# A change to a kernel

A Trainium2 kernel in raw Bass for eight cores. Each change is traced through the code before it is run; then its result is given, and at the end why.

## The inputs

From the reference program:

~~~python
D_MODEL = 1024
BATCH = 2
SEQ = 8192
DEPTH = 1
HEAD_DIM = 64
N_Q_HEADS = D_MODEL // HEAD_DIM
N_KV_HEADS = N_Q_HEADS // 8
GROUP = N_Q_HEADS // N_KV_HEADS
WINDOW = 128
BLOCK = 128
ATTN_WIDTH = N_Q_HEADS * HEAD_DIM
KV_WIDTH = N_KV_HEADS * HEAD_DIM
CONV_WIDTH = D_MODEL
CONV_K = 3
N_BRANCH = 2
D_FF = -(-8 * D_MODEL // (3 * 256)) * 256
IN_WIDTH = ATTN_WIDTH + 2 * KV_WIDTH + 3 * CONV_WIDTH + N_BRANCH * D_MODEL
N_MOD = 6
EPS = 1e-6
kernel_name = "hybrid_swa_sink_shortconv_gated_merge_adaln_block"
def setup_inputs(seed: int = 0) -> dict:
    key = jax.random.key(seed)
    ks = jax.random.split(key, 16)
    f32 = jnp.float32
    nrm = lambda k, shape, s: jax.random.normal(k, shape, f32) * s
    return {
        "x": nrm(ks[0], (BATCH, SEQ, D_MODEL), 1.0),
        "c": nrm(ks[1], (BATCH, D_MODEL), 1.0),
        "w_ada": nrm(ks[2], (DEPTH, D_MODEL, N_MOD * D_MODEL), D_MODEL ** -0.5),
        "b_ada": nrm(ks[3], (DEPTH, N_MOD * D_MODEL), 0.02),
        "g_mix": 1.0 + nrm(ks[4], (DEPTH, D_MODEL), 0.02),
        "w_in": nrm(ks[5], (DEPTH, D_MODEL, IN_WIDTH), D_MODEL ** -0.5),
        "b_in": nrm(ks[6], (DEPTH, IN_WIDTH), 0.02),
        "sinks": nrm(ks[7], (DEPTH, N_Q_HEADS), 0.5),
        "conv_w": nrm(ks[8], (DEPTH, CONV_K, CONV_WIDTH), CONV_K ** -0.5),
        "w_out": nrm(ks[9], (DEPTH, D_MODEL, D_MODEL), D_MODEL ** -0.5),
        "g_ffn": 1.0 + nrm(ks[10], (DEPTH, D_MODEL), 0.02),
        "w_ffn_in": nrm(ks[11], (DEPTH, D_MODEL, 2 * D_FF), D_MODEL ** -0.5),
        "w_ffn_out": nrm(ks[12], (DEPTH, D_FF, D_MODEL), D_FF ** -0.5),
        "g_final": 1.0 + nrm(ks[13], (D_MODEL,), 0.02),
    }
~~~

## The kernel

This version passes the check below. Parts that the changes do not touch are left out, as marked.

~~~python
import contextlib
import numpy as np
import concourse.bass as bass
import concourse.mybir as mybir
from concourse.bass_utils import run_bass_kernel_spmd
F32 = mybir.dt.float32
BF16 = mybir.dt.bfloat16
AF = mybir.ActivationFunctionType
ALU = mybir.AluOpType
AX = mybir.AxisListType
D = 1024
NT = 2048
NTH = NT + 128
DFF = 2816
NFC = 22
FGROUPS = [list(range(0, 8)), list(range(8, 15)), list(range(15, 22))]
NZ = 50
EPS = 1e-6
NCORES = 8
CW = 410
NCST = 163
class Op:
    __slots__ = ("eng", "fns", "deps", "cost", "prio", "dma", "nbytes", "idx", "sem", "value", "need",
                 "start", "end", "clock", "left", "users", "lat")
class Prog:
    ENGS = ("pe", "act", "dve", "pool", "sp")
    WINDOW = 0.25
    def __init__(self):
        self.ops = []
        self.segs = {}
        self.prio = 0.0
        self.sem_prev = {}
        self.last = {}
# ... lines 34 to 76 left out
    def op(self, eng, fns, reads=(), writes=(), cost=0.3, dma=None, nbytes=0, prio=None, after=(), lat=0.0):
        o = Op()
        o.eng, o.cost, o.dma, o.nbytes, o.lat = eng, cost, dma, nbytes, lat
        o.fns = fns if isinstance(fns, list) else [fns]
        o.idx = len(self.ops)
        o.prio = self.prio if prio is None else prio
        o.deps = {}
        o.need = False
        for iv in reads:
            for s in self._touch(*iv):
                if s[2] is not None:
                    o.deps[s[2].idx] = "raw"
                s[3].append(o)
        for iv in writes:
            for s in self._touch(*iv):
                if s[2] is not None:
                    o.deps.setdefault(s[2].idx, "waw")
                for rd in s[3]:
                    if rd is not o:
                        o.deps.setdefault(rd.idx, "war")
                s[2] = o
                s[3] = []
        for p in after:
            o.deps.setdefault(p.idx, "raw")
        if dma is not None:
            if dma in self.sem_prev:
                o.deps[self.sem_prev[dma].idx] = "raw"
            self.sem_prev[dma] = o
        o.deps.pop(o.idx, None)
        self.last[eng] = o
        self.ops.append(o)
        return o
    def schedule(self):
# ... lines 110 to 125 left out
        while done < len(ops):
# ... lines 127 to 133 left out
            e = first[1]
            lim = first[0] + (0.0 if e == "pe" else self.WINDOW)
            best = None
            for o in ready[e]:
# ... lines 138 to 156 left out
            for u in o.users:
                kind = u.deps[o.idx]
                if u.eng == e and o.dma is None:
                    r = o.end if (e == "pe" or kind == "war") else o.end + 0.06
                else:
                    r = o.end + (0.25 if e == "pe" else 0.12)
                u.value = None
                if u.left == len(u.deps):
# ... lines 165 to 171 left out
    def link(self):
        ops = self.ops
        for o in ops:
            for d, kind in o.deps.items():
                p = ops[d]
                if p.dma is None and o.dma is None and p.eng == o.eng and (p.eng == "pe" or kind == "war"):
                    continue
                p.need = True
        cnt = {e: 0 for e in self.ENGS}
        dcnt = {}
# ... lines 182 to 196 left out
        while len(placed) < total:
            moved = False
            for e in self.ENGS:
                while ptr[e] < len(self.order[e]):
# ... lines 201 to 205 left out
                    for d, kind in o.deps.items():
                        p = ops[d]
                        if p.dma is None and o.dma is None and p.eng == e and (e == "pe" or kind == "war"):
                            continue
                        need.append(p)
# ... lines 211 to 223 left out
                    ptr[e] += 1
                    moved = True
            if not moved:
                raise RuntimeError("the order cannot run")
        self.waits = waits
    def replay(self, eng, engine, sems):
        for o in self.order[eng]:
            for s, v in self.waits[o.idx].items():
                engine.wait_ge(sems[s], v)
            ins = None
            for fn in o.fns:
                ins = fn(engine)
            if o.dma is not None:
                ins.then_inc(sems[o.dma], 16)
            elif o.need:
                ins.then_inc(sems[eng], 1)
class Buf:
    def __init__(self, nc, name, offset, n, dt):
        self.t = nc.alloc_sbuf_tensor_at(name, [128, n], dt, offset=offset)
        self.at, self.n = offset, n
        self.es = 4 if dt == F32 else 2
    def __getitem__(self, ab):
        a, b = ab
        return self.t[:, a:b]
    def iv(self, a=0, b=None):
        b = self.n if b is None else b
        return ("s", self.at + a * self.es, self.at + b * self.es)
def act_us(n, ptr=1):
    return 0.17 + 0.09 * ptr + n * 0.000833
def dve_us(n, rate=1.0, psum=False):
    return (0.21 if psum else 0.17) + n * 0.00104 / rate
def pool_us(n):
    return 0.15 + n * 0.0023
MM = 0.2158
def build_program():
    nc = bass.Bass("TRN2", target_bir_lowering=False)
    P = Prog()
    def din(name, shape):
        return nc.dram_tensor(name, list(shape), F32, kind="ExternalInput").ap()
    xt_d = din("xt", [4, 128, 4096])
    xtok_d = din("xtok", [4, 128, 4096])
    xhalo_d = din("xhalo", [128, 1024])
    cst_d = din("cst", [128, NCST])
    msk_d = din("msk", [128, 1024])
    wada_d = din("w_ada_l", [6, 128, 8192])
    win_d = din("w_in_l", [NZ, 128, 1024])
    wout_d = din("w_out_l", [8, 128, 1024])
    wfi_d = din("w_fi_l", [2 * NFC, 128, 1024])
    wfo_d = din("w_fo_l", [NFC, 128, 1024])
    mscr_d = nc.dram_tensor("mscr", [4, 4, 1024], F32, kind="Internal").ap()
    out_d = nc.dram_tensor("out", [4, 128, 4096], F32, kind="ExternalOutput").ap()
    base = 16512
    A_X = base
    A_H = A_X + 65536
    A_MG = A_H + 34816
    A_K = A_MG + 32768
    A_V = A_K + 4352
    A_WS = A_V + 4352
    A_AT = A_WS + 16384
    A_C = A_AT + 48384
    def buf(name, at, n, dt):
        return Buf(nc, name, at, n, dt)
    X = buf("xres", A_X, 16384, F32)
    H = buf("h", A_H, 8 * NTH, BF16)
    MG = buf("mg", A_MG, 16384, BF16)
    KT = buf("kT", A_K, NTH, BF16)
    VS = buf("vS", A_V, NTH, BF16)
    WS = buf("ws", A_WS, 8192, BF16)
    QT = buf("qT", A_AT, 2048, BF16)
    U = buf("u", A_AT + 4096, 2052, F32)
    CV = buf("cv", A_AT + 12320, 2048, F32)
    TA = buf("ta", A_AT + 20512, 2048, F32)
    CX = buf("cx", A_AT + 28704, 820, F32)
    TG = buf("tg", A_AT + 32000, 1024, F32)
    RD = buf("rden", A_AT + 36096, 512, F32)
    NR = buf("nrm", A_AT + 38144, 768, F32)
    PT = buf("pT", A_AT + 41216, 3072, BF16)
    VT = buf("vT", A_AT + 47360, 512, BF16)
    XH = buf("xh", A_AT, 1024, F32)
    XN0 = buf("xn0", A_AT + 12320, 4096, BF16)
    XNH = buf("xnH", A_AT + 20512, 1024, BF16)
    XN = buf("xn", A_MG + 4096, 4096, BF16)
    XN1 = buf("xn1", A_AT + 28704, 4096, BF16)
    WA = [buf("wadaA", A_MG, 8192, BF16), buf("wadaB", A_MG + 16384, 8192, BF16)]
    MROW = buf("mrow", A_X, 1024, F32)
    FS = buf("fws", A_AT + 12320, 8192, BF16)
    SQ = buf("sq", A_AT + 28704, 1536, F32)
    ACC = buf("acc", A_AT, 1024, F32)
    RS = buf("rs", A_AT + 4096, 2048, F32)
    SG = buf("sg", A_AT + 41216, 1536, BF16)
    FO = buf("fwo", A_WS, 8192, BF16)
    F2 = buf("fws2", A_K, 4096, BF16)
    F3 = buf("fws3", A_AT + 34848, 2048, BF16)
    at = A_C
    places = {}
    for name, n, dt in (("cst", NCST, F32), ("mask", 896, BF16), ("onesf", 128, F32), ("onesb", 64, BF16),
                        ("scf", 8, F32), ("scb", 8, BF16), ("screp", 256, BF16), ("esink", 8, F32), ("hb", NZ, F32),
                        ("modc", 48, F32), ("a1", 8, F32), ("a2", 8, F32), ("ga1", 8, F32), ("eps", 1, F32),
                        ("mc4", 128, F32), ("ss", 20, F32), ("rstd", 20, F32), ("ident", 128, BF16)):
        places[name] = buf(name, at, n, dt)
        at += (n * (4 if dt == F32 else 2) + 31) // 32 * 32
    assert at <= 229344, at
    CST, MASK, ONESF, ONESB = places["cst"], places["mask"], places["onesf"], places["onesb"]
    SCF, SCB, SCREP, ESINK, HB = places["scf"], places["scb"], places["screp"], places["esink"], places["hb"]
    MODC, A1, A2, GA1, EPSC, MC4 = places["modc"], places["a1"], places["a2"], places["ga1"], places["eps"], places["mc4"]
    SS, RSTD, IDENT = places["ss"], places["rstd"], places["ident"]
    O_C, O_BADA, O_GMIX, O_GFFN, O_GFIN, O_BIN, O_SINK, O_CONV, O_FLAG = 0, 8, 56, 64, 72, 80, 130, 138, 162
    def cst(o, n=1):
        return CST[o, o + n]
    cst_iv = CST.iv()
    es = contextlib.ExitStack()
    with es:
        psum = es.enter_context(nc.psum_tensor("psum", [128, 4096], F32))
        def bank(b, n=1):
            return psum[:, b * 512:(b + n) * 512]
        def pv_(b, n=1):
            return ("p", b, b + n)
        banks = [0, 1, 2, 3]
        rot = [0]
        def nb():
            rot[0] += 1
            return banks[rot[0] % len(banks)]
        def h_iv(col, n):
            return [H.iv(k * NTH + col, k * NTH + col + n) for k in range(8)]
        def hk(k, col, n):
            return H[k * NTH + col, k * NTH + col + n]
        h3 = H.t[:].rearrange("p (k t) -> p k t", k=8)
        P.prio = 0
        P.op("sp", lambda e: e.dma_start(out=CST.t[:], in_=cst_d), writes=[cst_iv], dma="d_cst", cost=0.1, nbytes=83000)
        P.op("pool", lambda e: e.dma_start(out=IDENT.t[:], in_=msk_d[:, 896:1024]), writes=[IDENT.iv()], dma="d_id", cost=0.6, nbytes=65536)
        def load_x(tt, src, after=(), only=None):
            last = None
            for q in range(2) if only is None else (only,):
                a = tt * 4096 + q * 2048
                last = P.op("sp", lambda e, a=a, q=q: e.dma_start(out=X[a, a + 2048], in_=src[tt, :, q * 2048:(q + 1) * 2048]),
                     writes=[X.iv(a, a + 2048)], dma=f"d_x{tt}{q}", cost=0.1, nbytes=1048576, after=after)
            return last
        load_x(0, xtok_d)
        P.op("sp", lambda e: e.dma_start(out=XH.t[:], in_=xhalo_d), writes=[XH.iv()], dma="d_xh", cost=0.1, nbytes=524288)
        load_x(1, xtok_d)
        def load_wada(v, st, parts=4, after=(), only=None):
            w = 8192 // parts
            out = []
            for q in range(parts) if only is None else (only,):
                out.append(P.op("pool", lambda e, q=q: e.dma_start(out=st[q * w, (q + 1) * w], in_=wada_d[v, :, q * w:(q + 1) * w]),
                                writes=[st.iv(q * w, (q + 1) * w)], dma=f"d_wa{st.at}_{q}", cost=0.7, nbytes=4194304 // parts, after=after))
            return out
        load_wada(1, WA[0])
        wa_parts = load_wada(0, WA[1])
        zsrc = {}
        for zi in range(NZ):
            zsrc[zi] = (win_d, zi)
        for co in range(8):
            zsrc[NZ + co] = (wout_d, co)
        zloaded = set()
        def load_z(zi, after=()):
            if zi in zloaded or zi not in zsrc:
                return
            zloaded.add(zi)
            src, i = zsrc[zi]
            s = zi % 8
            P.op("pool", lambda e: e.dma_start(out=WS[s * 1024, (s + 1) * 1024], in_=src[i]),
                 writes=[WS.iv(s * 1024, (s + 1) * 1024)], dma=f"d_ws{s}", cost=0.6, nbytes=524288, after=after)
        for zi in range(8):
            load_z(zi)
        P.op("pool", lambda e: e.dma_start(out=MASK.t[:], in_=msk_d[:, 0:896]), writes=[MASK.iv()], dma="d_msk", cost=0.6, nbytes=458752)
        x2 = load_x(2, xtok_d, after=(P.sem_prev["d_ws4"],))
        load_x(3, xtok_d, after=(x2,))
        P.op("dve", lambda e: e.memset(EPSC.t[:], EPS), writes=[EPSC.iv()], cost=0.1)
        P.op("dve", lambda e: e.memset(ONESF.t[:], 1.0), writes=[ONESF.iv()], cost=0.2)
        P.op("dve", lambda e: e.memset(ONESB.t[:], 1.0), writes=[ONESB.iv()], cost=0.2)
        P.op("act", lambda e: e.activation(out=SCF.t[:], in_=cst(O_C, 8), func=AF.Silu), reads=[cst_iv], writes=[SCF.iv()], cost=1.5)
        P.op("dve", lambda e: e.tensor_copy(out=SCB.t[:], in_=SCF.t[:]), reads=[SCF.iv()], writes=[SCB.iv()], cost=0.17)
        P.op("dve", lambda e: e.tensor_copy(out=SCREP.t[:].rearrange("p (k n) -> p k n", k=8),
                                            in_=SCF.t[:].rearrange("p (k o) -> p k o", o=1).to_broadcast([128, 8, 32])),
             reads=[SCF.iv()], writes=[SCREP.iv()], cost=0.5)
        P.op("dve", lambda e: e.tensor_scalar(out=HB.t[:], in0=cst(O_BIN, NZ), scalar1=0.5, scalar2=None, op0=ALU.mult),
             reads=[cst_iv], writes=[HB.iv()], cost=0.2)
        P.op("act", lambda e: e.activation(out=ESINK.t[:], in_=cst(O_SINK, 8), func=AF.Exp), reads=[cst_iv], writes=[ESINK.iv()], cost=1.5)
        def rstd_of(total, n, sd, slack, b, in_psum):
            P.op("pe", [lambda e: e.matmul(bank(b)[:, 0:n], lhsT=ONESF.t[:], rhs=total[0][total[1], total[1] + n], start=True, stop=True)],
                 reads=[ONESF.iv(), total[0].iv(total[1], total[1] + n)], writes=[pv_(b)], cost=4 * n / 2400 + 0.2, lat=slack)
            d, o = sd
            P.op("act", lambda e: e.activation(out=d[o, o + n], in_=bank(b)[:, 0:n], func=AF.Sqrt, bias=EPSC.t[:], scale=1.0 / D),
                 reads=[pv_(b), EPSC.iv()], writes=[d.iv(o, o + n)], cost=act_us(n))
            P.op("dve", lambda e: e.reciprocal(out=bank(b)[:, 0:n] if in_psum else d[o + n, o + 2 * n], in_=d[o, o + n]),
                 reads=[d.iv(o, o + n)], writes=[pv_(b)] if in_psum else [d.iv(o + n, o + 2 * n)], cost=0.1 + n * 0.0066)
        def stats(src, a, nblk, s0, out, engs=("act",)):
            for i in range(nblk):
                if engs[i % len(engs)] == "dve":
                    P.op("dve", lambda e, i=i: e.scalar_tensor_tensor(out=out[i * 1024, (i + 1) * 1024], in0=src[a + i * 1024, a + (i + 1) * 1024],
                                                                      scalar=1.0, in1=src[a + i * 1024, a + (i + 1) * 1024], op0=ALU.mult,
                                                                      op1=ALU.mult, accum_out=SS[s0 + i, s0 + i + 1]),
                         reads=[src.iv(a + i * 1024, a + (i + 1) * 1024)],
                         writes=[out.iv(i * 1024, (i + 1) * 1024), SS.iv(s0 + i, s0 + i + 1)], cost=1.3)
                    continue
                P.op("act", lambda e, i=i: e.activation(out=out[i * 1024, (i + 1) * 1024], in_=src[a + i * 1024, a + (i + 1) * 1024],
                                                        func=AF.Square, accum_out=SS[s0 + i, s0 + i + 1]),
                     reads=[src.iv(a + i * 1024, a + (i + 1) * 1024)], writes=[out.iv(i * 1024, (i + 1) * 1024), SS.iv(s0 + i, s0 + i + 1)],
                     cost=1.24)
        def roots(s0, n):
            P.op("act", lambda e: e.activation(out=RSTD[s0, s0 + n], in_=SS[s0, s0 + n], func=AF.Sqrt, bias=EPSC.t[:], scale=1.0 / D),
                 reads=[SS.iv(s0, s0 + n), EPSC.iv()], writes=[RSTD.iv(s0, s0 + n)], cost=1.6)
            P.op("dve", lambda e: e.reciprocal(out=RSTD[s0, s0 + n], in_=RSTD[s0, s0 + n]),
                 reads=[RSTD.iv(s0, s0 + n)], writes=[RSTD.iv(s0, s0 + n)], cost=0.16)
        def scale(src, a, nblk, s0, out, engs):
            for i in range(nblk):
                io = dict(reads=[src.iv(a + i * 1024, a + (i + 1) * 1024), RSTD.iv(s0 + i, s0 + i + 1)],
                          writes=[out.iv(i * 1024, (i + 1) * 1024)])
                if engs[i] == "act":
                    P.op("act", lambda e, i=i: e.activation(out=out[i * 1024, (i + 1) * 1024], in_=src[a + i * 1024, a + (i + 1) * 1024],
                                                            func=AF.Copy, scale=RSTD[s0 + i, s0 + i + 1]), cost=1.15, **io)
                else:
                    P.op("dve", lambda e, i=i: e.tensor_scalar(out=out[i * 1024, (i + 1) * 1024], in0=src[a + i * 1024, a + (i + 1) * 1024],
                                                               scalar1=RSTD[s0 + i, s0 + i + 1], scalar2=None, op0=ALU.mult), cost=0.75, **io)
        def turn(xn, nblk, hcol, bks, engs, only=None):
            n = nblk * 128
            per = 1024 // n
            for g in range(8 // per) if only is None else only:
                b = bks[g] if bks else nb()
                tp = bank(b).bitcast(BF16)
                P.op("pe", [lambda e, j=j, i=i, g=g, tp=tp: e.transpose(tp[:, j * n + i * 128:j * n + (i + 1) * 128],
                                                                 xn[i * 1024 + (g * per + j) * 128, i * 1024 + (g * per + j + 1) * 128],
                                                                 IDENT.t[:]) for j in range(per) for i in range(nblk)],
                     reads=[xn.iv(), IDENT.iv()], writes=[pv_(b)], cost=0.105 * per * nblk)
                for j in range(per):
                    k = g * per + j
                    io = dict(reads=[pv_(b), A1.iv(), MODC.iv(0, 8)], writes=[H.iv(k * NTH + hcol, k * NTH + hcol + n)])
                    src = tp[:, j * n:(j + 1) * n]
                    if engs[g % len(engs)] == "act":
                        P.op("act", lambda e, k=k, src=src: e.activation(out=hk(k, hcol, n), in_=src, func=AF.Identity,
                                                                         bias=MODC[k, k + 1], scale=A1[k, k + 1]), cost=act_us(n), **io)
                    else:
                        P.op("dve", lambda e, k=k, src=src: e.tensor_scalar(out=hk(k, hcol, n), in0=src, scalar1=A1[k, k + 1],
                                                                            scalar2=MODC[k, k + 1], op0=ALU.mult, op1=ALU.add),
                             cost=0.1 + n * 0.00073, **io)
        def prep(tt):
            xn = XN if tt == 2 else XN1
            stats(X, tt * 4096, 4, 1 + 4 * tt, xn, ("act", "act", "act", "dve"))
            roots(1 + 4 * tt, 4)
            scale(X, tt * 4096, 4, 1 + 4 * tt, xn, ("dve", "act", "dve", "dve"))
        def turned(tt):
            turn(XN if tt == 2 else XN1, 4, 128 + 512 * tt, None, ("dve", "act") if tt == 2 else ("dve",))
        stats(X, 0, 4, 1, XN0)
        stats(XH, 0, 1, 0, XNH)
        roots(0, 5)
        scale(X, 0, 4, 1, XN0, ("dve", "act", "dve", "dve"))
        scale(XH, 0, 1, 0, XNH, ("act",))
        stats(X, 4096, 4, 5, XN1, ("act", "dve"))
        roots(5, 4)
        scale(X, 4096, 4, 5, XN1, ("dve", "act", "dve", "act"))
        def mods_cols(v, st, half):
            b = 2
            for k in range(8):
                P.op("pe", [lambda e, k=k, j=j: e.matmul(bank(b)[:, j:j + 1], lhsT=st[k * 1024 + j * 128, k * 1024 + (j + 1) * 128],
                                                         rhs=SCB[k, k + 1], start=(k == 0 and j == 0), stop=(k == 7 and j == 7),
                                                         skip_group_check=True) for j in range(8)],
                     reads=[st.iv(k * 1024, (k + 1) * 1024), SCB.iv()], writes=[pv_(b)], cost=0.8)
            P.op("dve", lambda e: e.tensor_tensor(out=MODC[v * 8, v * 8 + 8], in0=bank(b)[:, 0:8], in1=cst(O_BADA + 8 * v, 8), op=ALU.add),
                 reads=[pv_(b), cst_iv], writes=[MODC.iv(v * 8, v * 8 + 8)], cost=0.2)
        mods_cols(1, WA[0], 0)
        P.op("dve", lambda e: e.scalar_tensor_tensor(out=A1.t[:], in0=MODC[8, 16], scalar=1.0, in1=cst(O_GMIX, 8), op0=ALU.add, op1=ALU.mult),
             reads=[MODC.iv(8, 16), cst_iv], writes=[A1.iv()], cost=0.2)
        mods_cols(0, WA[1], 0)
        turn(XN0, 4, 128, (4, 5, 6, 7), ("dve", "act"))
        turn(XNH, 1, 0, (3,), ("dve",))
        turn(XN1, 4, 640, (0, 1), ("act", "dve"), (0, 1))
        rot[0] = 1
        turn(XN1, 4, 640, None, ("dve", "act"), (2, 3))
        uses = {zi: 4 for zi in range(NZ + 8)}
        for zi in [0, 1] + [2 + 6 * c + which for c in range(8) for which in (2, 3)]:
            uses[zi] = 5
        def used(zi):
            uses[zi] -= 1
            if uses[zi] == 0:
                load_z(zi + 8)
        def group(zi, col, n):
            s = zi % 8
            b = nb()
            P.op("pe", [lambda e, k=k: e.matmul(bank(b)[:, 0:n], lhsT=WS[s * 1024 + k * 128, s * 1024 + (k + 1) * 128],
                                                rhs=hk(k, col, n), start=(k == 0), stop=(k == 7)) for k in range(8)],
                 reads=[WS.iv(s * 1024, (s + 1) * 1024)] + h_iv(col, n), writes=[pv_(b)], cost=8 * max(n / 2400 + 0.0025, 0.1))
            used(zi)
            return b
        def bias(zi):
            return cst(O_BIN + zi)
        def k_tile(col, n):
            b = group(0, col, n)
            P.op("act", lambda e: e.activation(out=KT[col, col + n], in_=bank(b)[:, 0:n], func=AF.Identity, bias=bias(0)),
                 reads=[pv_(b), cst_iv], writes=[KT.iv(col, col + n)], cost=act_us(n))
        ident = IDENT.t[:]
        def v_tile(col, n):
            b = group(1, col, n)
            P.op("act", lambda e: e.activation(out=VT[0, n], in_=bank(b)[:, 0:n], func=AF.Identity, bias=bias(1)),
                 reads=[pv_(b), cst_iv], writes=[VT.iv(0, n)], cost=act_us(n))
            m = n // 128
            b2 = nb()
            tp = bank(b2).bitcast(BF16)
            P.op("pe", [lambda e, i=i: e.transpose(tp[:, i * 128:(i + 1) * 128], VT[i * 128, (i + 1) * 128], ident) for i in range(m)],
                 reads=[VT.iv(0, n), IDENT.iv()], writes=[pv_(b2)], cost=0.1 * m)
            P.op("dve", lambda e: e.tensor_copy(out=VS[col, col + n], in_=tp[:, 0:n]), reads=[pv_(b2)], writes=[VS.iv(col, col + n)],
                 cost=dve_us(n, 1, True))
        def k_v(tt):
            k_tile(128 + 512 * tt, 512)
            v_tile(128 + 512 * tt, 512)
        def ZB(c, which):
            return 2 + 6 * c + which
        Q_, GA_, CX_, CC_, CB_, GC_ = range(6)
        marks = []
        def q_tile(c, t):
            b = group(ZB(c, Q_), 128 + 512 * t, 512)
            marks.append(P.op("act", lambda e: e.activation(out=QT[512 * t, 512 * t + 512], in_=bank(b), func=AF.Identity, bias=bias(ZB(c, Q_))),
                 reads=[pv_(b), cst_iv], writes=[QT.iv(512 * t, 512 * t + 512)], cost=act_us(512)))
        def ga_tile(c, t):
            b = group(ZB(c, GA_), 128 + 512 * t, 512)
            z = ZB(c, GA_)
            P.op("act", lambda e: e.activation(out=TA[512 * t, 512 * t + 512], in_=bank(b), func=AF.Tanh, scale=0.5, bias=HB[z, z + 1]),
                 reads=[pv_(b), HB.iv()], writes=[TA.iv(512 * t, 512 * t + 512)], cost=act_us(512))
        cxn = [0]
        def cx_tile(c, j):
            b = group(ZB(c, CX_), 126 + CW * j, CW)
            o = (cxn[0] % 2) * CW
            P.op("act", lambda e: e.activation(out=CX[o, o + CW], in_=bank(b)[:, 0:CW], func=AF.Identity, bias=bias(ZB(c, CX_))),
                 reads=[pv_(b), cst_iv], writes=[CX.iv(o, o + CW)], cost=act_us(CW))
        def cc_tile(c, j):
            b = group(ZB(c, CC_), 126 + CW * j, CW)
            o = (cxn[0] % 2) * CW
            cxn[0] += 1
            P.op("dve", lambda e: e.scalar_tensor_tensor(out=U[CW * j, CW * j + CW], in0=bank(b)[:, 0:CW], scalar=bias(ZB(c, CC_)),
                                                         in1=CX[o, o + CW], op0=ALU.add, op1=ALU.mult),
                 reads=[pv_(b), cst_iv, CX.iv(o, o + CW)], writes=[U.iv(CW * j, CW * j + CW)], cost=dve_us(CW, 1, True))
            if j == 0:
                P.op("dve", lambda e: e.tensor_scalar(out=U[0, 2], in0=U[0, 2], scalar1=cst(O_FLAG), scalar2=None, op0=ALU.mult),
                     reads=[U.iv(0, 2), cst_iv], writes=[U.iv(0, 2)], cost=0.17)
        def taps(c, t):
            a = 512 * t
            P.op("act", lambda e: e.activation(out=CV[a, a + 512], in_=U[a, a + 512], func=AF.Copy, scale=cst(O_CONV + c)),
                 reads=[U.iv(a, a + 512), cst_iv], writes=[CV.iv(a, a + 512)], cost=act_us(512))
            for tap in (1, 2):
                P.op("dve", lambda e, tap=tap: e.scalar_tensor_tensor(out=CV[a, a + 512], in0=U[a + tap, a + tap + 512],
                                                                      scalar=cst(O_CONV + 8 * tap + c), in1=CV[a, a + 512],
                                                                      op0=ALU.mult, op1=ALU.add),
                     reads=[U.iv(a + tap, a + tap + 512), CV.iv(a, a + 512), cst_iv], writes=[CV.iv(a, a + 512)], cost=dve_us(512))
        def cb_tile(c, t):
            a = 512 * t
            b = group(ZB(c, CB_), 128 + a, 512)
            P.op("dve", lambda e: e.scalar_tensor_tensor(out=CV[a, a + 512], in0=bank(b), scalar=bias(ZB(c, CB_)), in1=CV[a, a + 512],
                                                         op0=ALU.add, op1=ALU.mult),
                 reads=[pv_(b), cst_iv, CV.iv(a, a + 512)], writes=[CV.iv(a, a + 512)], cost=dve_us(512, 1, True))
        tgn = [0]
        def gc_tile(c, t):
            a = 512 * t
            z = ZB(c, GC_)
            b = group(z, 128 + a, 512)
            o = (tgn[0] % 2) * 512
            tgn[0] += 1
            P.op("act", lambda e: e.activation(out=TG[o, o + 512], in_=bank(b), func=AF.Tanh, scale=0.5, bias=HB[z, z + 1]),
                 reads=[pv_(b), HB.iv()], writes=[TG.iv(o, o + 512)], cost=act_us(512))
            P.op("dve", lambda e: e.scalar_tensor_tensor(out=CV[a, a + 512], in0=TG[o, o + 512], scalar=1.0, in1=CV[a, a + 512],
                                                         op0=ALU.add, op1=ALU.mult),
                 reads=[TG.iv(o, o + 512), CV.iv(a, a + 512)], writes=[CV.iv(a, a + 512)], cost=dve_us(512))
        conv_done = set()
        pending = []
        def conv_ready(t):
            conv_done.add(t)
            for c, i in [p for p in pending if p[1] // 2 == t]:
                pending.remove((c, i))
                merge(c, i)
        sc2 = psum[:, 4 * 512:6 * 512].rearrange("p (h q) -> p h q", h=2)
        ptn = [0]
        def kbs(s):
            return [kb for kb in (2 * s - 1, 2 * s) if kb <= 15]
        def scores(c, s):
            fns = []
            ivs = []
            for x, kb in enumerate(kbs(s)):
# ... lines 600 to 603 left out
                for hd in range(2):
                    r0 = hd * 64
                    fns.append(lambda e, x=x, kb=kb, lo=lo, hi=hi, q0=q0, hd=hd, r0=r0: e.matmul(
                        bank(4 + hd)[:, x * 256 + lo:x * 256 + hi], lhsT=KT.t[r0:r0 + 64, (kb + 1) * 128:(kb + 2) * 128],
                        rhs=QT.t[r0:r0 + 64, q0:q0 + hi - lo], start=True, stop=True, skip_group_check=True, tile_position=(r0, 0)))
            P.op("pe", fns, reads=ivs, writes=[pv_(4, 2)], cost=0.17 + 0.11 * len(kbs(s)))
            c0 = 128 if s == 0 else 0
            c1 = 128 if s == 8 else 512
# ... lines 612 to 621 left out
        def pv(c, s, o):
            def part(kb, bk, c0, w, p0, start):
                out = []
                for den in (0, 256):
                    for hd in range(2):
                        r0 = hd * 64
                        lhs = ONESB.t[:, 0:64] if den else VS[(kb + 1) * 128 + r0, (kb + 1) * 128 + r0 + 64]
                        out.append(lambda e, hd=hd, r0=r0, lhs=lhs, den=den: e.matmul(
                            bank(bk)[r0:r0 + 64, den + c0:den + c0 + w], lhsT=lhs, rhs=PT[o + hd * 512 + p0, o + hd * 512 + p0 + w],
                            start=(start and den == 0), stop=False, skip_group_check=True, tile_position=(0, r0)))
                return out
            def ivs(kb):
                return [VS.iv((kb + 1) * 128, (kb + 2) * 128), ONESB.iv(), PT.iv(o, o + 1024)]
            if s > 0:
                P.op("pe", part(2 * s - 1, 6 + (s - 1) % 2, 128, 128, 0, False), reads=ivs(2 * s - 1), writes=[pv_(6 + (s - 1) % 2)], cost=0.25)
                post(c, s - 1)
            if s < 8:
                bk = 6 + s % 2
                P.op("pe", part(2 * s - 1, bk, 0, 128, 128, True) + part(2 * s, bk, 0, 256, 256, False),
                     reads=ivs(2 * s - 1) + ivs(2 * s), writes=[pv_(bk)], cost=0.6)
        def post(c, i):
# ... lines 643 to 646 left out
            rd, nr = RD[ro, ro + 256], NR[no, no + 256]
            riv, niv = RD.iv(ro, ro + 256), NR.iv(no, no + 256)
            P.op("act", lambda e: e.activation(out=rd, in_=bank(b)[:, 256:512], func=AF.Identity, bias=ESINK[c, c + 1]),
                 reads=[pv_(b), ESINK.iv()], writes=[riv], cost=act_us(256))
            P.op("dve", lambda e: e.reciprocal(out=rd, in_=rd), reads=[riv], writes=[riv], cost=1.75)
            P.op("dve", lambda e: e.tensor_tensor(out=nr, in0=bank(b)[:, 0:256], in1=rd, op=ALU.mult),
                 reads=[pv_(b), riv], writes=[niv], cost=dve_us(256, 1, True))
            P.op("dve", lambda e: e.scalar_tensor_tensor(out=nr, in0=TA[a, a + 256], scalar=1.0, in1=nr, op0=ALU.add, op1=ALU.mult),
                 reads=[TA.iv(a, a + 256), niv], writes=[niv], cost=dve_us(256))
            if i // 2 in conv_done:
                merge(c, i)
            else:
                pending.append((c, i))
        def merge(c, i):
            a = 256 * i
            no = (i % 3) * 256
            m0 = c * 2048 + a
            P.op("pool", lambda e: e.tensor_tensor(out=MG[m0, m0 + 256], in0=NR[no, no + 256], in1=CV[a, a + 256], op=ALU.add),
                 reads=[NR.iv(no, no + 256), CV.iv(a, a + 256)], writes=[MG.iv(m0, m0 + 256)], cost=pool_us(256))
        def mods_rows(slot, v):
            for hf in range(2):
                b = nb()
                P.op("pe", [lambda e, i=i, q=q, b=b, hf=hf: e.matmul(bank(b)[32 * q:32 * q + 32, :], lhsT=SCREP[(4 * i + q) * 32, (4 * i + q + 1) * 32],
                                                         rhs=WA[1][(4 * i + q) * 1024 + hf * 512, (4 * i + q) * 1024 + hf * 512 + 512],
                                                         start=(i == 0), stop=(i == 1), skip_group_check=True, tile_position=(0, 32 * q))
                            for i in range(2) for q in range(4)],
                     reads=[WA[1].iv(), SCREP.iv()], writes=[pv_(b)], cost=1.05, lat=5.0)
                P.op("act", lambda e, hf=hf, b=b: e.activation(out=MROW[hf * 512, hf * 512 + 512], in_=bank(b), func=AF.Copy),
                     reads=[pv_(b)], writes=[MROW.iv(hf * 512, hf * 512 + 512)], cost=act_us(512, 0))
            dv = ("d", slot, slot + 1)
            P.op("sp", lambda e: e.dma_start(out=mscr_d[slot], in_=MROW.t[0:128:32, :]), reads=[MROW.iv()], writes=[dv],
                 dma="d_mr", cost=0.1, nbytes=16384)
            mo = slot * 32
            P.op("sp", lambda e: e.dma_start(out=MC4[mo, mo + 32].rearrange("p (q j) -> p q j", q=4),
                                             in_=mscr_d[slot].rearrange("q (j p) -> p q j", p=128),
                                             allow_slow_non_contiguous=True),
                 reads=[dv], writes=[MC4.iv(mo, mo + 32)], dma="d_mc", cost=0.1, nbytes=600000)
            P.op("dve", lambda e: e.tensor_reduce(out=MODC[v * 8, v * 8 + 8], in_=MC4[mo, mo + 32].rearrange("p (q j) -> p j q", q=4),
                                                  axis=AX.X, op=ALU.add),
                 reads=[MC4.iv(mo, mo + 32)], writes=[MODC.iv(v * 8, v * 8 + 8)], cost=0.2, lat=25.0)
            P.op("dve", lambda e: e.tensor_tensor(out=MODC[v * 8, v * 8 + 8], in0=MODC[v * 8, v * 8 + 8], in1=cst(O_BADA + 8 * v, 8), op=ALU.add),
                 reads=[MODC.iv(v * 8, v * 8 + 8), cst_iv], writes=[MODC.iv(v * 8, v * 8 + 8)], cost=0.2)
            if v == 4:
                P.op("dve", lambda e: e.scalar_tensor_tensor(out=A2.t[:], in0=MODC[32, 40], scalar=1.0, in1=cst(O_GFFN, 8),
                                                             op0=ALU.add, op1=ALU.mult),
                     reads=[MODC.iv(32, 40), cst_iv], writes=[A2.iv()], cost=0.2)
            if v == 2:
                P.op("dve", lambda e: e.tensor_scalar(out=GA1.t[:], in0=MODC[16, 24], scalar1=0.5, scalar2=None, op0=ALU.mult),
                     reads=[MODC.iv(16, 24)], writes=[GA1.iv()], cost=0.2)
        pos = [100.0]
        def step_pos(n=1):
            pos[0] += n
            P.prio = pos[0]
        def conv_seq(c, with_first):
            seq = []
            for t in range(4):
                for j in ([0, 1] if t == 0 else [t + 1]):
                    seq.append(lambda j=j: cx_tile(c, j))
                    seq.append(lambda j=j: cc_tile(c, j))
                seq.append(lambda t=t: (taps(c, t), cb_tile(c, t)))
                seq.append(lambda t=t: (gc_tile(c, t), conv_ready(t)))
            return seq
        def attn(c, s):
            o = scores(c, s)
            pv(c, s, o)
        for c in range(8):
            conv_done.clear()
            if c == 0:
                order_t = [[lambda t=t: k_v(t), lambda t=t: q_tile(0, t), lambda t=t: ga_tile(0, t)] for t in range(4)]
                conv = conv_seq(0, True)
                cut = [0, 6, 10, 14, 18]
                seq = []
                for t in range(4):
                    seq += order_t[t]
                    if t == 0:
                        seq.append(lambda: (k_tile(0, 128), v_tile(0, 128)))
                        seq += conv[0:2]
                        seq.append(lambda: prep(2))
                    elif t == 1:
                        seq += conv[2:4]
                        seq.append(lambda: turned(2))
                        seq += conv[4:6]
                        seq.append(lambda: prep(3))
                    else:
                        if t == 2:
                            seq.append(lambda: turned(3))
                        seq += conv[cut[t - 1]:cut[t]]
                seq += conv[cut[3]:cut[4]]
            else:
                seq = [lambda t=t: q_tile(c, t) for t in range(4)] + [lambda t=t: ga_tile(c, t) for t in range(4)] + conv_seq(c, False)
            n = len(seq)
            first = n - 18
            steps = 0
            for i, f in enumerate(seq):
                step_pos()
                f()
                at = (c - 1) * n + i
                if c in (1, 2, 3):
                    m, r = divmod(at - 1, 19)
                    if 0 <= m < 4 and r % 3 == 0 and r < 12:
                        load_wada((3, 4, 2, 5)[m], WA[1], 4, after=(P.last["act"],), only=r // 3)
                    if 0 <= m < 4 and r == 15:
                        mods_rows(m, (3, 4, 2, 5)[m])
                if c in (4, 5) and i % 6 == 2 and i < 24:
                    load_x((c - 4) * 2 + i // 12, xt_d, after=(P.last["act"],), only=i // 6 % 2)
                if i >= first and steps < 9 and (i - first) % 2 == 1:
                    attn(c, steps)
                    steps += 1
            while steps < 9:
                attn(c, steps)
                steps += 1
            assert not pending
        def xi(tt, co, lo=0, n=512):
            a = (tt * 8 + co) * 512 + lo
            return a, a + n
        sqn = [0]
        def square_add(tt, co, lo, n, acc, addeng):
            a0, a1 = xi(tt, co, lo, n)
            if co == 0:
                P.op("act", lambda e: e.activation(out=ACC[acc, acc + n], in_=X[a0, a1], func=AF.Square),
                     reads=[X.iv(a0, a1)], writes=[ACC.iv(acc, acc + n)], cost=act_us(n, 0))
                return
            o = (sqn[0] % 3) * 512
            sqn[0] += 1
            P.op("act", lambda e: e.activation(out=SQ[o, o + n], in_=X[a0, a1], func=AF.Square),
                 reads=[X.iv(a0, a1)], writes=[SQ.iv(o, o + n)], cost=act_us(n, 0))
            P.op(addeng, lambda e: e.tensor_tensor(out=ACC[acc, acc + n], in0=ACC[acc, acc + n], in1=SQ[o, o + n], op=ALU.add),
                 reads=[ACC.iv(acc, acc + n), SQ.iv(o, o + n)], writes=[ACC.iv(acc, acc + n)],
                 cost=pool_us(n) if addeng == "pool" else dve_us(n))
        def w_out(tt, co):
            zi = NZ + co
            s = zi % 8
            b = nb()
            P.op("pe", [lambda e, c=c: e.matmul(bank(b), lhsT=WS[s * 1024 + c * 128, s * 1024 + (c + 1) * 128],
                                                rhs=MG[c * 2048 + tt * 512, c * 2048 + (tt + 1) * 512], start=(c == 0), stop=(c == 7))
                        for c in range(8)],
                 reads=[WS.iv(s * 1024, (s + 1) * 1024)] + [MG.iv(c * 2048 + tt * 512, c * 2048 + (tt + 1) * 512) for c in range(8)],
                 writes=[pv_(b)], cost=8 * MM)
            a0, a1 = xi(tt, co)
            P.op("dve", lambda e: e.scalar_tensor_tensor(out=X[a0, a1], in0=bank(b), scalar=GA1[co, co + 1], in1=X[a0, a1],
                                                         op0=ALU.mult, op1=ALU.add),
                 reads=[pv_(b), GA1.iv(), X.iv(a0, a1)], writes=[X.iv(a0, a1)], cost=dve_us(512, 1, True))
            square_add(tt, co, 0, 512, (tt % 2) * 512, "pool")
        def second_norm(tt):
            ro = (tt % 2) * 1024
            sb = 6 + tt % 2
            rstd_of((ACC, (tt % 2) * 512), 512, (RS, ro), 1.5, sb, True)
            P.prio = pos[0] + (16 if tt in (1, 2) else 9)
            for k in range(8):
                a = tt * 4096 + k * 512
                P.op("dve", lambda e, a=a, k=k: e.tensor_tensor(out=hk(k, 128 + 512 * tt, 512), in0=X[a, a + 512], in1=bank(sb), op=ALU.mult),
                     reads=[X.iv(a, a + 512), pv_(sb)], writes=[H.iv(k * NTH + 128 + 512 * tt, k * NTH + 640 + 512 * tt)],
                     cost=dve_us(512, 1, True))
            for k in range(8):
                iv = H.iv(k * NTH + 128 + 512 * tt, k * NTH + 640 + 512 * tt)
# ... lines 802 to 806 left out
        def fslot(zi):
            if zi < LASTZ + 8:
                return FS, zi % 8 * 1024
            i = zi - LASTZ - 8
            return (F2, i * 1024) if i < 4 else (F3, (i - 4) * 1024)
        LASTZ = 2 * FGROUPS[2][0]
        def load_f(zi):
            if zi in floaded or zi >= 2 * NFC:
                return
            floaded.add(zi)
            w, o = fslot(zi)
            P.op("pool", lambda e: e.dma_start(out=w[o, o + 1024], in_=wfi_d[zi]),
                 writes=[w.iv(o, o + 1024)], dma=f"d_f{w.at}_{o}", cost=0.6, nbytes=524288)
        def load_fo(jl, j):
            P.op("pool", lambda e: e.dma_start(out=FO[jl * 1024, (jl + 1) * 1024], in_=wfo_d[j]),
                 writes=[FO.iv(jl * 1024, (jl + 1) * 1024)], dma=f"d_fo{jl}", cost=0.6, nbytes=524288)
        def ff_in(j, jl, tt):
            bs = []
            for z in (2 * j, 2 * j + 1):
                w, wo = fslot(z)
                b = nb()
                bs.append(b)
                P.op("pe", [lambda e, k=k, w=w, wo=wo, b=b: e.matmul(bank(b), lhsT=w[wo + k * 128, wo + (k + 1) * 128],
                                                                     rhs=hk(k, 128 + tt * 512, 512), start=(k == 0), stop=(k == 7)) for k in range(8)],
                     reads=[w.iv(wo, wo + 1024)] + h_iv(128 + tt * 512, 512), writes=[pv_(b)], cost=8 * MM)
# ... lines 832 to 836 left out
            P.op("dve", lambda e: e.tensor_tensor(out=MG[m0, m0 + 512], in0=bank(bs[1]), in1=SG[o, o + 512], op=ALU.mult),
                 reads=[pv_(bs[1]), SG.iv(o, o + 512)], writes=[MG.iv(m0, m0 + 512)], cost=dve_us(512, 1, True))
        def ff_out(nj, tt, co, lo, n):
            b = nb()
            P.op("pe", [lambda e, jl=jl: e.matmul(bank(b)[:, 0:n], lhsT=FO[jl * 1024 + co * 128, jl * 1024 + (co + 1) * 128],
                                                  rhs=MG[jl * 2048 + tt * 512 + lo, jl * 2048 + tt * 512 + lo + n],
                                                  start=(jl == 0), stop=(jl == nj - 1)) for jl in range(nj)],
                 reads=[FO.iv(jl * 1024 + co * 128, jl * 1024 + (co + 1) * 128) for jl in range(nj)]
                 + [MG.iv(jl * 2048 + tt * 512 + lo, jl * 2048 + tt * 512 + lo + n) for jl in range(nj)],
                 writes=[pv_(b)], cost=nj * max(n / 2400 + 0.0025, 0.1))
            a0, a1 = xi(tt, co, lo, n)
            P.op("dve", lambda e: e.scalar_tensor_tensor(out=X[a0, a1], in0=bank(b)[:, 0:n], scalar=MODC[40 + co, 41 + co], in1=X[a0, a1],
                                                         op0=ALU.mult, op1=ALU.add),
                 reads=[pv_(b), MODC.iv(40, 48), X.iv(a0, a1)], writes=[X.iv(a0, a1)], cost=dve_us(n, 1, True))
        outs = []
        def finish_tile(tt, lo, n, i, on_dve=()):
# ... lines 853 to 881 left out
        for what, tt in (("w", 0), ("w", 1), ("w", 2), ("f", 0), ("w", 3), ("f", 1), ("f", 2), ("f", 3)):
# ... lines 883 to 891 left out
        for G, js in enumerate(FGROUPS):
# ... lines 893 to 907 left out
            def out_of(i, tt, lo, n, cos, end):
                for co in cos:
                    step_pos()
                    ff_out(nj, tt, co, lo, n)
                    if last:
                        square_add(tt, co, lo, n, (i % 2) * 512, "pool" if not end or co in (1, 2) else "dve")
                if last and n == 512:
                    finish_tile(tt, lo, n, i)
            def in_of(tt, part):
                for j in part:
                    step_pos(2)
                    ff_in(j, js.index(j), tt)
# ... lines 920 to 929 left out
            out_of(3, 3, 0, 256, every, False)
            out_of(4, 3, 256, 256, every, True)
            finish_tile(3, 0, 256, 3, (6, 7))
            finish_tile(3, 256, 256, 4, every)
# ... lines 934 to 936 left out
        for s in list(Prog.ENGS) + sorted(P.dma_cnt):
            sems[s] = es.enter_context(nc.semaphore("s_" + s))
        block = es.enter_context(nc.Block())
        @block.tensor
        def _(eng):
            P.replay("pe", eng, sems)
        @block.scalar
        def _(eng):
            P.replay("act", eng, sems)
        @block.vector
        def _(eng):
            P.replay("dve", eng, sems)
        @block.gpsimd
        def _(eng):
            P.replay("pool", eng, sems)
        @block.sync
        def _(eng):
            P.replay("sp", eng, sems)
            for i in range(8):
                eng.wait_ge(sems[f"d_o{i}"], P.dma_cnt[f"d_o{i}"])
    return nc, P
def _col(vec, nchunks):
    return np.asarray(vec, np.float32).reshape(nchunks, 128).T
# ... lines 960 to 1017 left out
_CACHE = {}
def kernel(x, c, w_ada, b_ada, g_mix, w_in, b_in, sinks, conv_w, w_out, g_ffn, w_ffn_in, w_ffn_out, g_final):
    in_maps = prepare_inputs(x, c, w_ada, b_ada, g_mix, w_in, b_in, sinks, conv_w, w_out, g_ffn, w_ffn_in, w_ffn_out, g_final)
    if "nc" not in _CACHE:
        _CACHE["nc"] = build_program()[0]
    nc = _CACHE["nc"]
    res = run_bass_kernel_spmd(nc, in_maps, core_ids=list(range(NCORES)))
    out = np.empty((2, 4 * NT, D), np.float32)
    for i in range(NCORES):
        o = res.results[i]["out"].reshape(4, 128, 8, 512)
        out[i // 4, (i % 4) * NT:(i % 4 + 1) * NT] = np.transpose(o, (0, 3, 2, 1)).reshape(NT, D)
    return out
~~~

## The check

Each version is built for the chip and then run in the instruction-level simulator with its race detector on. The run must end, and the outputs must be finite and agree with the reference within bounds. A version can fail by a data race, a semaphore race, a deadlock, NaN or inf, wrong values, a read of memory that it has not written, or a refusal by the build. The simulator fills memory that was never written with NaN and refuses most reads of bytes that still belong to an earlier tile.

## Change 1, to the kernel above

~~~diff
--- before.py
+++ after.py
@@ -303,6 +303,7 @@
     XN0 = buf("xn0", A_AT + 12320, 4096, BF16)
     XNH = buf("xnH", A_AT + 20512, 1024, BF16)
     XN = buf("xn", A_MG + 4096, 4096, BF16)
+    XN3 = buf("xn3", A_MG + 12288, 4096, BF16)
     XN1 = buf("xn1", A_AT + 28704, 4096, BF16)
     WA = [buf("wadaA", A_MG, 8192, BF16), buf("wadaB", A_MG + 16384, 8192, BF16)]
     MROW = buf("mrow", A_X, 1024, F32)
@@ -458,12 +459,12 @@
                                                                             scalar2=MODC[k, k + 1], op0=ALU.mult, op1=ALU.add),
                              cost=0.1 + n * 0.00073, **io)
         def prep(tt):
-            xn = XN if tt == 2 else XN1
-            stats(X, tt * 4096, 4, 1 + 4 * tt, xn, ("act", "act", "act", "dve"))
+            xn = XN if tt == 2 else XN3
+            stats(X, tt * 4096, 4, 1 + 4 * tt, xn, ("act", "dve"))
             roots(1 + 4 * tt, 4)
             scale(X, tt * 4096, 4, 1 + 4 * tt, xn, ("dve", "act", "dve", "dve"))
         def turned(tt):
-            turn(XN if tt == 2 else XN1, 4, 128 + 512 * tt, None, ("dve", "act") if tt == 2 else ("dve",))
+            turn(XN if tt == 2 else XN3, 4, 128 + 512 * tt, None, ("dve", "act") if tt == 2 else ("dve",))
         stats(X, 0, 4, 1, XN0)
         stats(XH, 0, 1, 0, XNH)
         roots(0, 5)
@@ -485,11 +486,12 @@
         P.op("dve", lambda e: e.scalar_tensor_tensor(out=A1.t[:], in0=MODC[8, 16], scalar=1.0, in1=cst(O_GMIX, 8), op0=ALU.add, op1=ALU.mult),
              reads=[MODC.iv(8, 16), cst_iv], writes=[A1.iv()], cost=0.2)
         mods_cols(0, WA[1], 0)
+        P.op("pe", [lambda e: e.matmul(bank(2), lhsT=XN0[0, 128], rhs=XN0[0, 512], start=True, stop=True) for _ in range(7)],
+             reads=[XN0.iv()], writes=[pv_(2)], cost=3.0)
         turn(XN0, 4, 128, (4, 5, 6, 7), ("dve", "act"))
         turn(XNH, 1, 0, (3,), ("dve",))
         turn(XN1, 4, 640, (0, 1), ("act", "dve"), (0, 1))
         rot[0] = 1
-        turn(XN1, 4, 640, None, ("dve", "act"), (2, 3))
         uses = {zi: 4 for zi in range(NZ + 8)}
         for zi in [0, 1] + [2 + 6 * c + which for c in range(8) for which in (2, 3)]:
             uses[zi] = 5
@@ -719,6 +721,7 @@
                 for t in range(4):
                     seq += order_t[t]
                     if t == 0:
+                        seq.insert(1, lambda: turn(XN1, 4, 640, None, ("dve", "act"), (2, 3)))
                         seq.append(lambda: (k_tile(0, 128), v_tile(0, 128)))
                         seq += conv[0:2]
                         seq.append(lambda: prep(2))
~~~

### Trace

1. The diff, in order.
 - New `XN3` at `A_MG + 12288`, 4096 BF16, 8192 bytes.
 - `prep`: tt=3 uses `XN3` instead of `XN1`; the stats engines become ("act","dve").
 - `turned`: tt=3 reads `XN3`.
 - New PE op: seven matmuls into bank 2, with `XN0` as both operands.
 - `turn(XN1, 4, 640, None, ..., (2, 3))` leaves the prologue and becomes an entry of c=0's `seq`, inserted at index 1.

2. Which bytes does `XN3` share? Relative to A_MG it is 12288..20480. `XN` ends at 4096+8192 = 12288, so they only touch. `WA[0]` covers 0..16384 and `WA[1]` 16384..32768, so `XN3` straddles both. Their readers are `mods_cols(1, WA[0])` and `mods_cols(0, WA[1])`, recorded long before `prep(3)`. `Buf.iv` gives absolute byte addresses, so the tracker in `op` sees the overlap under any name: the stats writes gain "war" on those PE ops and "waw" on the DMAs. The body of `_touch` is left out. The readers are on PE and the writers on ACT/DVE, so the skip in `link` does not apply.

3. Does anything overwrite `XN3` before `turned(3)` reads it? MG for c=0 is written by `merge` at elements 0..2048, bytes 0..4096. Bytes 12288..16384 belong to c=3, and 16384..20480 to c=4. `load_wada(3, WA[1], ...)` starts at c=1, part 0 writing bytes 16384..20480. `turned(3)` sits in c=0 at t=2 and declares `reads=[xn.iv(), ...]`, so the DMA gets a "war" edge on the transposes. A DMA op never meets the skip, since `o.dma is None` is false.

4. Is `XN3` whole before it is read? `stats` writes blocks 0,2 on ACT and 1,3 on DVE; `scale` then writes all four, 0..4096. Blocks 1 and 2 change engine between the two passes or stay on it. Across engines, and for same-engine "waw", a wait is kept, because only "war" is skipped off PE. The SS columns 13..16 are each written once, and `roots(13, 4)` reads all four. The DVE form with `accum_out` already has matching operands in SBUF.

5. The new matmuls: lhsT is [128,128] bf16, rhs [128,512] bf16, out [128,512] F32, exactly one bank of 2 KiB. All are legal. `XN0` was filled by `scale(X, 0, 4, 1, XN0, ...)`, declared as a read. Could bank 2 be overwritten before MODC is taken? The `mods_cols(0)` DVE op reads `pv_(2)`; the new op writes it, giving a cross-engine "war" that is kept. Every `mods_cols` piece also writes `pv_(2)`, so none can slide past. The result is unused; the next user of bank 2 begins with start=True, and the Trainium skill's PSUM page says such a matmul clears the bits and overwrites. PE to PE order needs no semaphore there, since the same page has PSUM writes landing in issue order. `taps` later writes CV over `XN0` and takes the PE read as a dependency.

6. The moved turn. c=0 begins `k_v(0)`, turn, `q_tile(0,0)`, `ga_tile(0,0)`, halo, `cx_tile(0,0)`, `cc_tile(0,0)`, `prep(2)`. Is `XN1` still intact? It spans A_AT+28704..36896, over CX, TG and the head of RD. The first writer of those is `cx_tile(0,0)`, recorded after the turn. `ga_tile` writes TA, ending at 28704, so it does not touch it. QT and VT lie elsewhere.

7. Is H read too early? With n=512, per=2, groups 2 and 3 fill k=4..7, columns 640..1152. `k_v(0)` reads 128..640; the halo reads 0..128; `cx_tile(0,0)` reads 126..536. The first reader of 640 and beyond is `k_v(1)`, after the turn; `cx_tile` j=1 (536..946) comes after that. The last c=0 tile reads columns from `turned(3)`, recorded before `order_t[3]`.

8. Do indices shift? For c=0, n and `first = n - 18` both grow by one, and so does the position of every later entry, so attention steps stay aligned. `load_wada` acts only for c>=1, whose seq is unchanged. `rot[0] = 1` now makes `k_tile` take bank 2; the rotation declares each bank it uses. The inserted lambda captures no loop variable.

9. Can this deadlock? All new edges point to earlier indices. The body of `schedule` is partly left out, but printed dependencies are acyclic.

10. Weighing: no fault found. The riskiest new access is `XN3` over `WA[1]`'s first part, closed by `writes=[st.iv(q * w, (q + 1) * w)]` against `reads=[xn.iv(), IDENT.iv()]`. The forecast is a pass, with the matmuls acting as filler that keeps PE busy.

Verdict before the run: it passes the check (chance of passing: 94 in 100).

### Result

The version passed the check. It also gave the right result on a Trainium2 chip.

## Why change 1 passed

A near version failed with a data race:

~~~text
RaceCondition: Single-core race (core 0)
WRITE(xn1_63) without proper synchronization with prior op READ(tg_54) which is DVE instruction #56, but this WRITE is only synchronized with DVE instructions through #55.
Prior Instruction I-7635 : DVE TensorScalarPtr out=[dt.float32@cv_51_set:[[2048, 128], [1, 512]]] in=[dt.float32@tg_54_set:[[1024, 128], [1, 512]], 1, dt.float32@cv_51_set:[[2048, 128], [1, 512]]] op0=AluOpType.add reverse0=False op1=AluOpType.mult reverse1=False apply_transpose=False is_tensor_scalar_addr=False is_scalar_tensor_tensor=True is_tensor_tensor_scan=False negate_second_output=False  update:S[s_dve]++1
[cut]
~~~

From that version to this one:

~~~diff
--- before.py
+++ after.py
@@ -304,4 +304,5 @@
     XNH = buf("xnH", A_AT + 20512, 1024, BF16)
     XN = buf("xn", A_MG + 4096, 4096, BF16)
+    XN3 = buf("xn3", A_MG + 12288, 4096, BF16)
     XN1 = buf("xn1", A_AT + 28704, 4096, BF16)
     WA = [buf("wadaA", A_MG, 8192, BF16), buf("wadaB", A_MG + 16384, 8192, BF16)]
@@ -459,10 +460,10 @@
                              cost=0.1 + n * 0.00073, **io)
         def prep(tt):
-            xn = XN if tt == 2 else XN1
+            xn = XN if tt == 2 else XN3
             stats(X, tt * 4096, 4, 1 + 4 * tt, xn, ("act", "dve"))
             roots(1 + 4 * tt, 4)
             scale(X, tt * 4096, 4, 1 + 4 * tt, xn, ("dve", "act", "dve", "dve"))
         def turned(tt):
-            turn(XN if tt == 2 else XN1, 4, 128 + 512 * tt, None, ("dve", "act") if tt == 2 else ("dve",))
+            turn(XN if tt == 2 else XN3, 4, 128 + 512 * tt, None, ("dve", "act") if tt == 2 else ("dve",))
         stats(X, 0, 4, 1, XN0)
         stats(XH, 0, 1, 0, XNH)
~~~

The easiest break is `prep(3)` with stats on `("act", "dve")`. `link` drops a dependency between two non-DMA ops when `p.eng == o.eng` and `kind == "war"`, both where it sets `p.need` and where it collects the waits that `replay` emits, so a DVE write gets no wait of its own on an earlier DVE read of the same bytes.

In the near version, `prep(3)` wrote `XN1`, A_AT+28704 to 36896. Block 1, on DVE, covers 30752 to 32800. `gc_tile(0, 0)`, recorded just before, reads `TG[0, 512]` on DVE, 32000 to 34048. The overlap is 32000 to 32800, and the edge is a same-engine "war". The message fits: a write of `xn1` ordered only through DVE #55, while the `tg` read is #56. The printed part of the message does not name the writer, but the code leaves stats block 1: it is the only DVE stats write over that slot, and the DVE `scale` write of block 2 follows the ACT stats write of the same bytes, whose cross-engine "war" edge on the `TG` read is kept.

`XN3 = buf("xn3", A_MG + 12288, 4096, BF16)` moves these writes over the `WA` buffers. Their earlier readers are the PE matmuls of `mods_cols`, so those "war" edges cross engines and keep their waits.

The first kernel also used `XN1`, but with `("act", "act", "act", "dve")`. Block 1 was on ACT, and the DVE block, 34848 to 36896, missed the `TG` slot in use. The deciding rule comes from the code's skip together with the message.

The trace in hindsight. The forecast was right. Step 2 decided it: it placed `XN3` over `WA`, saw that "the readers are on PE and the writers on ACT/DVE", and so found the skip inapplicable. Step 6 closes the other reuse of `XN1`, where PE reads precede the ACT write of `CX`. Recounted and holding: `XN3` at 12288 to 20480, SS columns 13 to 16, H columns 640 to 1152, bank 2 for the first `k_tile`. Step 4 blurs the engines: blocks 0, 1 and 2 change engine, block 3 stays on DVE with a kept "waw". Steps 2 and 9 rest partly on left-out `_touch` and `schedule`; the pass settles both for this version. The trace did not name the DVE-over-DVE reuse that the move avoids.

To carry over. When a change moves writes onto another engine over a reused buffer, list the earlier readers of exactly those bytes on that engine, because a tracker that skips same-engine write-after-read edges leaves them without a wait.
